# A change to a kernel

A Trainium2 kernel in Tile for eight cores. Each change is traced through the code before it is run; then its result is given, and at the end why.

## The inputs

From the reference program:

~~~python
D_MODEL = 1024
BATCH = 1
SEQ = 128
DEPTH = 1
DEC_BATCH = 1
DEC_SEQ = 1024
PAST_LEN = 128
GRID_W = 64
D_FOURIER = 512
N_FOURIER_GROUPS = 8
FOURIER_GROUP = D_FOURIER // N_FOURIER_GROUPS
D_RWKV = D_MODEL - D_FOURIER
HEAD_SIZE = 64
N_RWKV_HEADS = D_RWKV // HEAD_SIZE
DECAY_LORA = 64
ICLR_LORA = 64
GATE_LORA = 128
D_RWKV_IN = 3 * D_RWKV + 2 * DECAY_LORA + 2 * ICLR_LORA + GATE_LORA
D_IN = D_FOURIER + D_RWKV_IN
D_FF = 2816
N_MOD = 9
RMS_EPS = 1e-6
GN_EPS = 64e-5
kernel_name = 'hybrid_fnet_rwkv7_diffusion_step'
_drawn_inputs = setup_float32
def setup_float32(seed: int = 0) -> dict:
    key = jax.random.key(0)
    ks = jax.random.split(key, 32)
    f32 = jnp.float32
    def nrm(k, shape, s):
        return jax.random.normal(k, shape, f32) * s
    def unif(k, shape, lo, hi):
        return jax.random.uniform(k, shape, f32, lo, hi)
    L = DEPTH
    st_shape = (DEC_BATCH, DEPTH, N_RWKV_HEADS, HEAD_SIZE, HEAD_SIZE)
    return {
        'x_prompt': nrm(ks[0], (BATCH, SEQ, D_MODEL), 1.0),
        'x_sample': nrm(ks[1], (DEC_BATCH, DEC_SEQ, D_MODEL), 1.0),
        'state_fwd': nrm(ks[2], st_shape, 0.5),
        'state_bwd': nrm(ks[3], st_shape, 0.5),
        'c': nrm(ks[4], (DEC_BATCH, D_MODEL), 1.0),
        'c_ctx': nrm(ks[5], (D_MODEL,), 1.0),
        'w_mod': nrm(ks[6], (L, D_MODEL, N_MOD * D_MODEL), 0.5 * D_MODEL ** -0.5),
        'b_mod': nrm(ks[7], (L, N_MOD * D_MODEL), 0.02),
        'norm_g': 1.0 + nrm(ks[8], (L, 3, D_MODEL), 0.05),
        'ffn_w_gate': nrm(ks[9], (L, 2, D_MODEL, D_FF), D_MODEL ** -0.5),
        'ffn_w_up': nrm(ks[10], (L, 2, D_MODEL, D_FF), D_MODEL ** -0.5),
        'ffn_w_down': nrm(ks[11], (L, 2, D_FF, D_MODEL), D_FF ** -0.5),
        'w_in': nrm(ks[12], (L, D_MODEL, D_IN), D_MODEL ** -0.5),
        'shift_mu': unif(ks[13], (L, D_RWKV_IN), 0.2, 0.8),
        'decay_w0': unif(ks[14], (L, 2, D_RWKV), -6.0, -1.0),
        'decay_w2': nrm(ks[15], (L, 2, DECAY_LORA, D_RWKV), 0.5 * DECAY_LORA ** -0.5),
        'iclr_a0': nrm(ks[16], (L, 2, D_RWKV), 0.1),
        'iclr_a2': nrm(ks[17], (L, 2, ICLR_LORA, D_RWKV), 0.5 * ICLR_LORA ** -0.5),
        'gate_g2': nrm(ks[18], (L, GATE_LORA, D_RWKV), GATE_LORA ** -0.5),
        'k_k': 0.85 + nrm(ks[19], (L, D_RWKV), 0.05),
        'k_a': 1.0 + nrm(ks[20], (L, D_RWKV), 0.05),
        'r_k': nrm(ks[21], (L, D_RWKV), 0.1),
        'ln_x_w': 1.0 + nrm(ks[22], (L, D_RWKV), 0.05),
        'ln_x_b': nrm(ks[23], (L, D_RWKV), 0.02),
        'w_out': nrm(ks[24], (L, D_MODEL, D_MODEL), D_MODEL ** -0.5),
        'final_norm': 1.0 + nrm(ks[25], (D_MODEL,), 0.05),
    }
def setup_float32(seed=0):
    import zlib
    import numpy as np
    out = dict(_drawn_inputs(seed))
    spreads = {}
    factors = {'state_fwd': 8.0, 'state_bwd': 8.0, 'ln_x_w': 8.0, 'ln_x_b': 34.479}
    for name, (base, spread) in spreads.items():
        noise = np.random.default_rng([zlib.crc32(name.encode()), seed]).standard_normal(out[name].shape)
        drawn = base * np.exp(spread * noise) if base else spread * noise
        out[name] = jnp.asarray(drawn.astype(out[name].dtype))
    for name, factor in factors.items():
        out[name] = (out[name] * factor).astype(out[name].dtype)
    return out
def setup_inputs():
    return {k: jnp.asarray(v).astype(jnp.bfloat16) for k, v in setup_float32(0).items()}
~~~

## The kernel

This version passes the check below. Parts that the changes do not touch are left out, as marked.

~~~python
import math
import ml_dtypes
import numpy as np
import concourse.bass as bass
from concourse import mybir
from concourse.kernels.custom_comms.mesh import (
    tile_mesh_allgather_device,
    tile_mesh_alltoall_device,
)
_MESH = ("core_a", "core_b", "hbm")
_ALL = [list(range(8))]
ACT = mybir.ActivationFunctionType
ALU = mybir.AluOpType
BF = mybir.dt.bfloat16
F32 = mybir.dt.float32
LAM = math.exp(-0.5)
ND = 1024
NFF = 2816
NM = 22
NRING = 19
def input_shard_spec():
    last2 = (None, _MESH)
    return {
        "x_prompt": (None, _MESH, None),
# ... lines 25 to 32 stand in the diff
        "iclr_a2": (None, None, None, _MESH),
        "gate_g2": (None, None, _MESH),
        "k_k": last2,
        "k_a": last2,
        "r_k": last2,
        "ln_x_w": last2,
        "ln_x_b": last2,
    }
def _consts():
    eye = np.eye(128, dtype=np.float32)
    e64 = np.eye(64, dtype=np.float32)
    z64 = np.zeros((64, 64), np.float32)
    e2 = np.block([[e64, e64], [e64, e64]])
    blk = np.kron(np.eye(2, dtype=np.float32), np.ones((64, 64), np.float32))
    ones = np.full((128, 128), 1.0 / ND, np.float32)
# ... lines 48 to 55 left out
    scan = np.ones((128, 18, 66), np.float32)
    scan[:, :, 0] = 0.0
    cls = f(np.arange(128)[:, None] % 4 == np.arange(4)[None, :])
    parts = [eye, ones, e2, cls, blk, maskx, maskz, i64, -i64, scan.reshape(128, -1)]
    names = ["eye", "ones", "e2", "cls", "blk", "maskx", "maskz", "i64", "ni64", "scan"]
# ... lines 61 to 86 left out
def bc(ap, axis, n):
    a = ap.unsqueeze(axis)
    shape = list(a.shape)
    shape[axis] = n
    return a.to_broadcast(shape)
def kernel(tc, ins, outs):
# ... lines 93 to 97 left out
    from contextlib import ExitStack
    es = ExitStack()
    with es:
        per = es.enter_context(tc.sbuf_pool(name="per", bufs=1))
        ring = es.enter_context(tc.sbuf_pool(name="ring", bufs=NRING))
        tmp = es.enter_context(tc.sbuf_pool(name="tmp", bufs=3))
        pp = es.enter_context(tc.psum_pool(name="pp", bufs=1))
        def sb(shape, dt, name):
            return per.tile(shape, dt, name=name)
        def ps(shape, dt=F32, tag="mm", bufs=4):
            return pp.tile(shape, dt, name=tag, tag=tag, bufs=bufs)
        flip = [0]
        def cp(out, in_, eng=None):
            if eng is None:
                flip[0] ^= 1
                eng = "v" if flip[0] else "s"
            if eng == "v":
                nc.vector.tensor_copy(out, in_)
            elif eng == "s":
                nc.scalar.copy(out, in_)
            else:
                nc.gpsimd.tensor_copy(out, in_)
# ... lines 120 to 126 stand in the diff
            o, w = offs[n]
            return cm[:, o : o + w]
        eye = C_("eye")
        x_in = sb([128, ND], BF, "x_in")
        xp_big = sb([72, ND], BF, "xp_in")
# ... lines 132 to 145 stand in the diff
            dma(out=out, in_=in_)
            if small:
                small.pop(0)()
        def wtile(gate=None):
            w = ring.tile([128, 4096], BF, name="w")
            if gate is not None:
                nc.vector.tensor_copy(
                    w[0:1, :].rearrange("p (q x) -> p q x", q=16)[:, :, 0], bc(gate, 1, 16)
                )
            return w
        def load_cols(src, c0, n, gate=None):
            w = wtile(gate)
            wv = w[:].rearrange("p (k c) -> p k c", k=8)
            s = src.rearrange("(k p) c -> p k c", p=128)
            for h in range(4):
                wdma(
                    out=wv[:, 2 * h : 2 * h + 2, 0:n],
# ... lines 163 to 169 stand in the diff
        nc.gpsimd.memset(a2bd[:], 0.0)
        g2 = sb([128, 64], BF, "g2")
        lnw = sb([128, 64], BF, "lnw")
        lnb = sb([128, 64], BF, "lnb")
        st_in = sb([128, 64], BF, "st_in")
        dft = sb([128, 9, 2, 128], BF, "dft")
        def later(out, in_):
            small.append(lambda: dma(out=out, in_=in_))
        def pair_row(r, a):
# ... lines 179 to 228 stand in the diff
            )
        xT = sb([128, 8, 144], F32, "xT")
        for hf in range(2):
            tp = ps([128, 4, 144], BF)
            for q in range(4):
                k = hf * 4 + q
                nc.tensor.transpose(
                    tp[:, q, 0:128], x_in[:, k * 128 : k * 128 + 128], eye[:]
                )
                nc.tensor.transpose(
# ... lines 239 to 245 stand in the diff
            q = tmp.tile(shape, F32, name=nm + "q", bufs=2)
            nc.vector.tensor_scalar(
                out=y[:].bitcast(I32), in0=x.bitcast(I32), scalar1=-0.5, scalar2=1597463007.0, op0=ALU.mult, op1=ALU.add
            )
            for _ in range(2):
                nc.vector.tensor_tensor(out=q[:], in0=y[:], in1=y[:], op=ALU.mult)
                nc.vector.scalar_tensor_tensor(out=q[:], in0=x, scalar=-0.5, in1=q[:], op0=ALU.mult, op1=ALU.mult)
# ... lines 253 to 287 stand in the diff
            for a, b, s in pieces:
# ... lines 289 to 295 stand in the diff
                )
        def ffn_load(f, gate):
            gs, us, ds = [], [], [None] * 4
            s = ins["ffn_w_down"][0, f].rearrange("(k p) c -> p k c", p=128)
            def down(ks, pairs):
                w = wtile(gate[0])
                out = []
                for j, pr in enumerate(pairs):
                    nk = 16 if ks == 0 else 6
                    wv = w[:, j * 1536 : j * 1536 + nk * 256].rearrange("p (k c) -> p k c", c=256)
                    for h in range(0, nk, 4):
                        e = min(nk, h + 4)
                        wdma(out=wv[:, h:e, :], in_=s[:, ks + h : ks + e, pr * 256 : pr * 256 + 256])
                    out.append(wv)
                return out
            def go():
                for b in range(6):
                    n = 512 if b < 5 else 256
                    for lst, nm in ((gs, "ffn_w_gate"), (us, "ffn_w_up")):
                        g = None if f == 0 and b == 0 and not us and not gs[1:] and nm == "ffn_w_gate" else gate[0]
                        lst.append(load_cols(ins[nm][0, f], 512 * b, n, g))
                        yield
                    if stream_after and b == 1:
                        small.extend(stream_after.pop())
                for p in (0, 2):
                    (lo,) = down(0, [p])
                    yield
                    h0, h1_ = down(16, [p, p + 1])
                    yield
                    (l1,) = down(0, [p + 1])
                    ds[p], ds[p + 1] = (lo, h0), (l1, h1_)
                    yield
            return (gs, us, ds), go()
        def take(gen, n=99):
            for _ in range(n):
                if next(gen, gen) is gen:
                    break
        FULL = [(0, 144, 0)]
        def ffn_up(h, w):
            gs, us, ds = w
            act = tmp.tile([128, NM, 144], BF, name="act", bufs=1)
            split = 3
            gus = [ps([128, 2, 144]) for _ in range(split)]
            def mms(gu, m, a, b):
                for j, wt in enumerate((gs, us)):
                    for k in range(8):
                        mm(
                            gu[:, j, a:b],
                            wt[m // 4][:, k, (m % 4) * 128 : (m % 4) * 128 + 128],
                            h[:, k, a:b],
                            start=(k == 0),
                            stop=(k == 7),
                        )
            def post(gu, m):
                sg = tmp.tile([128, 144], BF, name="sg")
                nc.scalar.activation(sg[:], gu[:, 0, :], ACT.Silu)
                nc.vector.tensor_tensor(out=act[:, m, :], in0=gu[:, 1, :], in1=sg[:], op=ALU.mult)
            for a, b, _ in HALF:
                for m in range(split):
                    mms(gus[m], m, a, b)
                    if a:
                        post(gus[m], m)
            for m in range(split, NM):
                gu = ps([128, 2, 144])
                mms(gu, m, 0, 144)
                post(gu, m)
            return act
        def down_mms(acc, act, ds, m, a, b):
            lo, hi_ = ds[m // 2]
            for k in range(NM):
                wv, kk_ = (lo, k) if k < 16 else (hi_, k - 16)
                mm(
                    acc[:, 0 : b - a],
                    wv[:, kk_, (m % 2) * 128 : (m % 2) * 128 + 128],
                    act[:, k, a:b],
                    start=(k == 0),
# ... lines 372 to 378 stand in the diff
        pair_row(1, ins["iclr_a0"][0:1])
        for q, nm in enumerate(("k_k", "k_a", "r_k")):
            pair_row(2 + q, twice(ins[nm][0:1]))
        for q in range(3):
# ... lines 383 to 388 stand in the diff
            later(a2bd[h, h], ins["iclr_a2"][0, d])
        later(g2[:], ins["gate_g2"][0])
        later(lnw[:], ins["ln_x_w"][0].partition_broadcast(128))
# ... lines 392 to 412 stand in the diff
        nc.vector.tensor_copy(smu[:], VT[:, 62:65])
        nc.vector.tensor_scalar(
            out=smu[0:64, :], in0=VT[0:64, 62:65], scalar1=-1.0, scalar2=1.0, op0=ALU.mult, op1=ALU.add
        )
        sml = sb([128, 3, 7], F32, "sml")
        for q in range(3):
            col = VT[:, 65 + q : 66 + q]
            nc.vector.tensor_scalar(
                out=sml[:, q, 0:1], in0=col, scalar1=-1.0, scalar2=1.0, op0=ALU.mult, op1=ALU.add
            )
            nc.vector.tensor_scalar(out=sml[:, q, 1:5], in0=C_("cls"), scalar1=col, scalar2=None, op0=ALU.mult)
            nc.vector.tensor_tensor(out=sml[:, q, 5:7], in0=sml[:, q, 1:3], in1=sml[:, q, 3:5], op=ALU.add)
            for j in range(7):
                nc.vector.tensor_scalar(
                    out=Dm[:, q, j, :], in0=eye, scalar1=sml[:, q, j : j + 1], scalar2=None, op0=ALU.mult
                )
        for q in range(3):
            nc.vector.tensor_scalar(
                out=Dx[:, q, :], in0=C_("e2"), scalar1=smu[:, q : q + 1], scalar2=None, op0=ALU.mult
            )
        Db = sb([64, 3, 4, 128], BF, "Db")
        smx = sb([64, 3, 4], F32, "smx")
        for q in range(3):
            col = VT[0:64, 62 + q : 63 + q]
            nc.vector.tensor_scalar(
                out=smx[:, q, 0:2], in0=C_("cls")[0:64, 2:4], scalar1=col, scalar2=None, op0=ALU.mult
            )
            nc.vector.scalar_tensor_tensor(
                out=smx[:, q, 2:4], in0=C_("cls")[0:64, 0:2], scalar=col, in1=smx[:, q, 0:2], op0=ALU.mult, op1=ALU.add
            )
            for j in range(4):
                nc.vector.tensor_scalar(
                    out=Db[:, q, j, :], in0=C_("e2")[0:64], scalar1=smx[:, q, j : j + 1], scalar2=None, op0=ALU.mult
                )
        vsc = sb([128, 5], F32, "vsc")
        nc.vector.tensor_scalar(
            out=vsc[:, 0:1], in0=VT[:, 60:61], scalar1=-0.5, scalar2=1.0, op0=ALU.mult, op1=ALU.add
        )
        nc.vector.tensor_scalar(out=vsc[:, 1:2], in0=VT[:, 59:60], scalar1=1024.0, scalar2=None, op0=ALU.mult)
        nc.vector.tensor_scalar(out=vsc[:, 2:4], in0=VT[:, 57:59], scalar1=0.5, scalar2=None, op0=ALU.mult)
        nc.vector.tensor_scalar(out=vsc[:, 4:5], in0=VT[:, 60:61], scalar1=0.5, scalar2=None, op0=ALU.mult)
        g2h = sb([128, 2, 64], BF, "g2h")
        nc.vector.tensor_scalar(out=g2h[:, 0, :], in0=g2[:], scalar1=0.5, scalar2=None, op0=ALU.mult)
# ... lines 456 to 478 stand in the diff
            ap = t[:, o : o + n]
            return ap.rearrange(pat, **kw) if pat else ap
        ch = lambda t, o: sub(t, o, 1152, "p (c x) -> p c x", x=64)
        ch2 = lambda t, o: sub(t, o, 2304, "p (c a x) -> p c a x", a=2, x=64)
        ch3 = lambda t, o: sub(t, o, 3456, "p (c a x) -> p c a x", a=3, x=64)
# ... lines 484 to 513 left out
        hs = slice(64, 128)
# ... lines 515 to 517 left out
        nc.gpsimd.tensor_copy(Bc[:, :, 1, :], bc(C_("ni64"), 1, 18))
        nc.gpsimd.tensor_copy(AR[:, :, 2, :], bc(C_("i64"), 1, 18))
# ... lines 520 to 527 left out
        def shift(X):
            flat = X.rearrange("p r a t -> p (r a t)")
            seg = X.rearrange("p r a t -> p (r a) t")
            def mv(j, step, d, s_, eng):
                eng(out=d[64 + j : 128 : step], in_=s_[j:64:step])
            q0, q1 = nc.sync.dma_start, nc.gpsimd.dma_start
            mv(0, 4, flat[:, 1:3528], flat[:, 0:3527], q0)
            mv(1, 4, flat[:, 0:3527], flat[:, 1:3528], q0)
            mv(2, 4, seg[:, :, 65:129], seg[:, :, 0:64], q0)
            mv(3, 4, seg[:, :, 0:64], seg[:, :, 65:129], q0)
# ... lines 538 to 544 stand in the diff
        cp(sL, pl[:], "v")
        fl = lambda t: t.rearrange("p r a t -> p r (a t)")
        tile_mesh_allgather_device(
            tc, fl(rL), sL.rearrange("p a t -> p (a t)"), "R p f -> S p R f", replica_groups=_ALL
        )
        for i in range(4):
            pr = ps([128, 3, 144])
            for j, w in enumerate((wr, wk, wv_)):
                for k in range(8):
                    mm(pr[:, j, :], w[:, k, i * 128 : i * 128 + 128], h2[:, k, :], start=(k == 0), stop=(k == 7))
            for e in range(2):
                hs = slice(64 * e, 64 * e + 64)
                eng = "v" if e == 0 else "s"
                cp(
# ... lines 559 to 562 left out
                cp(sX[0:64, 2 * i + e, :, 130:146], pr[hs, :, 128:144], eng)
        tile_mesh_alltoall_device(tc, fl(RX[0:64]), fl(sX[0:64]), replica_groups=_ALL)
        shift(RX)
        for i in range(0, 4, 2):
            pr = ps([128, 2, 144])
            for j in range(2):
                for k in range(8):
                    mm(pr[:, j, :], wu[:, k, (i + j) * 128 : (i + j) * 128 + 128], h2[:, k, :], start=(k == 0), stop=(k == 7))
            for e in range(2):
                cp(
# ... lines 573 to 576 left out
        tile_mesh_alltoall_device(tc, rU[0:64], sU[0:64], replica_groups=_ALL)
        gate = RX[64:65, 7, 2, 144:145]
        for hf in range(2):
            nc.vector.tensor_copy(v8[hf][0:1, 0:2049:2048], bc(gate, 1, 2))
            for q in range(2):
                dma(
# ... lines 583 to 585 left out
        nc.vector.tensor_copy(dft[0:1, 0, 0, 0:1], gate)
        dma(out=dft[:].rearrange("p a b c -> p (a b c)"), in_=cdft_d[:, :])
        w_out_t = []
        for hh in range(2):
            w = wtile(gate)
            nc.vector.tensor_copy(
                w[64:65, :].rearrange("p (q x) -> p q x", q=16)[:, :, 0], bc(gate, 1, 16)
            )
            wv2 = w[:].rearrange("p (k c) -> p k c", k=4)
            src = ins["w_out"][0].rearrange("(two r p) c -> two p r c", two=2, p=64)
            for e in range(2):
                for r in range(0, 4, 2):
                    dma(out=wv2[64 * e : 64 * e + 64, r : r + 2, :], in_=src[e, :, 4 * hh + r : 4 * hh + r + 2, :])
            w_out_t.append(wv2)
# ... lines 600 to 605 stand in the diff
            D = [Dm[:, a, j, :] for j in range(7)]
            src = lambda r0, r1, x0, x1: rL[:, r0:r1, a, x0:x1]
            kw = dict(start=False, stop=True, skip_group_check=True)
            for g in range(2):
                P = ps([128, 512], tag=tags[g], bufs=NB[tags[g]])
                Pv = P[:].rearrange("p (r q x) -> p r q x", r=4, q=2)
                R = 4 * g
                mm(P[:].rearrange("p (r t) -> p r t", r=4), D[0], src(R, R + 4, 0, 128), start=True, stop=True)
                s4 = src(R, R + 4, 0, 128).rearrange("p r (q x) -> p r q x", q=2)
                mm(Pv[:, :, :, 1:64], D[1], s4[:, :, :, 0:63], **kw)
                mm(Pv[:, :, :, 0:63], D[2], s4[:, :, :, 1:64], **kw)
                mm(Pv[:, :, 1, :], D[3], src(R, R + 4, 0, 64), **kw)
                lo = 1 if g == 0 else 0
                mm(Pv[:, lo:4, 0, :], D[3], src(R + lo - 1, R + 3, 64, 128), **kw)
                mm(Pv[:, :, 0, :], D[4], src(R, R + 4, 64, 128), **kw)
                hi = 3 if g == 1 else 4
                mm(Pv[:, 0:hi, 1, :], D[4], src(R + 1, R + 1 + hi, 0, 64), **kw)
                yield g, P[:]
            P = ps([128, 128], tag=tags[2], bufs=NB[tags[2]])
            Pv = P[:].rearrange("p (r x) -> p r x", r=8)
            mm(Pv, D[0], src(0, 8, 128, 144), start=True, stop=True)
            mm(Pv[:, :, 1:16], D[5], src(0, 8, 128, 143), **kw)
            mm(Pv[:, 1:8, 0:1], D[5], src(0, 7, 143, 144), **kw)
            mm(Pv[:, :, 0:15], D[6], src(0, 8, 129, 144), **kw)
            mm(Pv[:, 0:7, 15:16], D[6], src(1, 8, 128, 129), **kw)
            yield 2, P[:]
        def mixX(a):
            low = slice(0, 64)
            D = [Db[low, a, j, :] for j in range(4)]
            src = lambda r0, r1, x0, x1: RX[low, r0:r1, a, x0:x1]
            kw = dict(start=False, stop=True, skip_group_check=True)
            for g in range(2):
                P = ps([128, 512])
                Pv = P[:].rearrange("p (r q x) -> p r q x", r=4, q=2)
# ... lines 640 to 642 left out
                mm(Pv[:, lo:4, 0, :], D[0], src(R + lo - 1, R + 3, 65, 129), **kw)
                hi = 3 if g == 1 else 4
                mm(Pv[:, 0:hi, 1, :], D[1], src(R + 1, R + 1 + hi, 0, 64), **kw)
                yield g, P[:]
            P = ps([128, 128])
            Pv = P[:].rearrange("p (r x) -> p r x", r=8)
            mm(P[:], Dx[:, a, :], RX[:, :, a, 130:146], start=True, stop=True)
            mm(Pv[:, 1:8, 0:1], D[2], src(0, 7, 145, 146), **kw)
            mm(Pv[:, 0:7, 15:16], D[3], src(1, 8, 130, 131), **kw)
            yield 2, P[:]
        CG = [(0, 8), (8, 16), (16, 18)]
        HS = [slice(0, 64), slice(64, 128)]
        tt = nc.vector.tensor_tensor
        ET = mybir.EngineType
        def w_mm(g):
# ... lines 658 to 660 left out
            nc.scalar.activation(kdT[:, t0:t1], P[:, 0 : t1 - t0], ACT.Tanh, bias=vsc[:, 2:3], scale=0.5)
# ... lines 662 to 703 left out
        def products(g, P):
            (t0, t1), (c0, c1) = GC[g], CG[g]
            sl = slice(t0, t1)
# ... lines 707 to 715 left out
        order.enter_context(tc.manual_schedule(engines={ET.PE}))
        with tc.manual_schedule(engines={ET.Activation, ET.DVE}):
# ... lines 718 to 765 left out
        for (c0, c1), (t0, t1) in zip(CG, GC):
# ... lines 767 to 772 left out
        for c0 in range(0, 18, 2):
# ... lines 774 to 779 left out
        for c0 in range(0, 18, 4):
# ... lines 781 to 814 left out
        def tr(src, I=I64):
# ... lines 816 to 848 left out
        for c0, c1 in G3:
# ... lines 850 to 909 left out
        for _ in rest:
            pass
        for c0 in [0, 12, 4, 8, 16]:
# ... lines 913 to 926 left out
        for c0 in [0, 12, 4, 8, 16]:
# ... lines 928 to 947 left out
        for _ in per_chunk(nfn, lambda a, b, P: cp(NN[:, a:b], P, "s")):
# ... lines 949 to 987 left out
        chf = pp.tile([128, 8, 64], F32, name="chf")
        chb = pp.tile([128, 8, 64], F32, name="chb")
        yps = pp.tile([128, 8, 64], F32, name="yps")
# ... lines 991 to 1015 left out
        def y_part(R, o, final, first=True):
# ... lines 1017 to 1024 left out
        def y_out(Rs, src):
# ... lines 1026 to 1049 left out
            for p in range(0, n, 2):
# ... lines 1051 to 1058 left out
                if m == 2:
                    a, b = Rs[p : p + 2]
                    cp(sM[64:128, a : b + 1 : b - a, 0:128], tp[64:128], "v" if p else "s")
                else:
                    cp(sM[64:128, :, 128:144], tp[64:128, 0, :].rearrange("p (r x) -> p r x", r=8), "s")
# ... lines 1064 to 1068 left out
        def prompt_end():
            P = ps([64, 128], BF)
            nc.tensor.transpose(P[:], fin[:], eye)
            fst = sb([64, 128], BF, "fst")
            cp(fst[:], P[:], "v")
            fsa = sb([64, 8, 128], BF, "fsa")
            tile_mesh_allgather_device(tc, fsa[:], fst[:], "R p f -> S p R f", replica_groups=_ALL)
            for d in range(2):
                dma(
# ... lines 1078 to 1080 left out
        for i in range(15):
            step(i, 15 - i, False)
            next(four, 0)
            if i == 1:
                step(16, 17, False)
                for R in (3, 4, 2, 5, 1, 6, 0, 7):
                    y_part(R, yps[:, R, :], False, R == 3)
# ... lines 1088 to 1091 left out
            if i == 4:
                prompt_end()
                nc.scalar.activation(dum[:, 0:1], fin[0:1, 0:1], ACT.Silu)
            if i == 5:
                fill.append(y_out([8], [yp8[:]]))
            if i in (9, 11, 13):
                Rs = {9: (3, 4), 11: (2, 5), 13: (1, 6)}[i]
                for R in Rs:
                    y_part(R, yps[:, R, :], True)
                if i < 13:
                    fill.append(y_out(Rs, [yps[:, R, :] for R in Rs]))
            for _ in range(2):
                if fill and next(fill[0], fill) is fill:
                    fill.pop(0)
        for R in (0, 7):
            y_part(R, yps[:, R, :], True)
        for g in fill:
            take(g)
        Rs = (1, 6, 0, 7)
        take(y_out(Rs, [yps[:, R, :] for R in Rs]))
        take(four)
        take(gen2, 3)
        order.close()
        tile_mesh_alltoall_device(tc, rM, sM, replica_groups=_ALL)
        gate2[0] = rM[0:1, 0, 0:1]
        take(gen2)
        h3 = h_tile()
        for hi, (a, b, pieces) in enumerate(HALF):
            for m in range(8):
                acc = ps([128, 72])
                for r in range(8):
                    mm(
                        acc[:],
                        w_out_t[r // 4][:, r % 4, m * 128 : m * 128 + 128],
                        rM[:, r, a:b],
                        start=(r == 0),
# ... lines 1128 to 1134 stand in the diff
            ms = ms[0:72, 0, 0:1]
            op = ps([72, 1024], BF, tag="yps" if hi else "fo", bufs=1)
            t = tmp.tile([128, 8, 72], BF, name="t", bufs=2)
            sqs = []
            def finish(m):
                nc.tensor.transpose(op[:, m * 128 : m * 128 + 128], t[:, m, :], eye[:])
                mm(ms, sqs[m][:], C_("ones")[:, 0:1], start=(m == 0), stop=(m == 7))
            for m in range(8):
                acc = ps([128, 72])
                down_mms(acc, act, w2[2], m, a, b)
                resid_add(m, acc, 2, pieces, a)
                nc.scalar.activation(t[:, m, :], xT[:, m, a:b], ACT.Copy, scale=VT[:, 49 + m : 50 + m])
                sq = tmp.tile([128, 72], BF, name="sqf", bufs=4)
                nc.scalar.square(sq[:], xT[:, m, a:b])
                sqs.append(sq)
# ... lines 1150 to 1153 left out
            me = tmp.tile([72, 2], F32, name="mef", bufs=2)
            nc.vector.tensor_scalar(out=me[:, 0:1], in0=ms, scalar1=1e-6, scalar2=None, op0=ALU.add)
            rs = rsqrt(me[:, 0:1], [72, 1], "fn")
            yS = x_in if hi == 0 else xp_big
            nc.vector.tensor_scalar(out=yS[0:72, 0:512], in0=op[:, 0:512], scalar1=rs[:, 0:1], scalar2=None, op0=ALU.mult)
            nc.scalar.activation(yS[0:72, 512:1024], op[:, 512:1024], ACT.Copy, scale=rs[:, 0:1])
            ys = outs[1][0].rearrange("(r p) c -> p r c", p=128)
            for hf in range(2):
                sl = slice(512 * hf, 512 * hf + 512)
                g = wtile()[0:72, :].rearrange("p (r c) -> p r c", r=8)
                tile_mesh_allgather_device(tc, g, yS[0:72, sl], "R p f -> S p R f", replica_groups=_ALL)
                if hi == 0:
                    dma(out=ys[0:72, :, sl], in_=g)
                else:
                    dma(out=ys[72:128, :, sl], in_=g[0:56])
                    dma(out=outs[0][0].rearrange("(r p) c -> p r c", p=16)[:, :, sl], in_=g[56:72])
~~~

## The check

Each version is built for the chip and then run in the instruction-level simulator with its race detector on. The run must end, and the outputs must be finite and agree with the reference within bounds. A version can fail by a data race, a semaphore race, a deadlock, NaN or inf, wrong values, a read of memory that it has not written, or a refusal by the build. The simulator fills memory that was never written with NaN and refuses most reads of bytes that still belong to an earlier tile. Tile gives a tile its slot at its first write; tiles of one tag take their slots in the order in which the code first writes them, while other ready work may be reordered; a deadlock over slots is found when the kernel is built.

## Change 1, to the kernel above

~~~diff
--- before.py
+++ after.py
@@ -25,8 +25,9 @@
         "x_sample": (None, _MESH, None),
         "state_fwd": (None, None, _MESH, None, None),
         "state_bwd": (None, None, _MESH, None, None),
-        "w_mod": (None, None, _MESH),
-        "b_mod": last2,
+        "c": last2,
+        "c_ctx": (_MESH,),
+        "w_mod": (None, _MESH, None),
         "decay_w0": (None, None, _MESH),
         "decay_w2": (None, None, None, _MESH),
         "iclr_a0": (None, None, _MESH),
@@ -120,7 +121,8 @@
         mm = nc.tensor.matmul
         dma = nc.sync.dma_start
         adma = nc.scalar.dma_start
-        V = sb([57, 128], BF, "V")
+        V = sb([34, 128], BF, "V")
+        V3 = sb([72, 128], BF, "V3")
         V2 = sb([11, 128], BF, "V2")
         cm = sb([128, main_np.shape[1]], BF, "cm")
         def C_(n):
@@ -132,14 +134,14 @@
         xp_in = xp_big[0:16, :]
         def rows(dst, r, n, ap, eng):
             eng(out=dst[r : r + n, :], in_=ap.rearrange("(k p) -> k p", p=128))
-        rows(V, 0, 8, ins["c"][0], adma)
-        rows(V, 8, 8, ins["c_ctx"][:], adma)
+        rows(V, 0, 1, ins["c"][0], adma)
+        rows(V, 1, 1, ins["c_ctx"][:], adma)
         adma(out=cm[:, 0:256], in_=cmain_d[:, 0:256])
         adma(out=x_in[:], in_=ins["x_sample"][0])
         adma(out=xp_in[:], in_=ins["x_prompt"][0])
-        rows(V, 16, 9, ins["b_mod"][0], adma)
-        adma(out=V[25:49, :], in_=ins["norm_g"][0].rearrange("n (k p) -> (n k) p", p=128))
-        rows(V, 49, 8, ins["final_norm"][:], adma)
+        adma(out=V[2:26, :], in_=ins["norm_g"][0].rearrange("n (k p) -> (n k) p", p=128))
+        rows(V, 26, 8, ins["final_norm"][:], adma)
+        rows(V3, 0, 72, ins["b_mod"][0], adma)
         small = []
         stream_after = []
         def wdma(out, in_):
@@ -163,7 +165,26 @@
                     in_=s[:, 2 * h : 2 * h + 2, c0 : c0 + n],
                 )
             return wv
-        wm = [load_cols(ins["w_mod"][0], 384 * b, 384) for b in range(3)]
+        def wm_load(w, c0, n):
+            for e in range(0, n, 1792):
+                x = min(1792, n - e)
+                dma(out=w[:, e : e + x], in_=ins["w_mod"][0][:, c0 + e : c0 + e + x])
+        wm = [wtile() for _ in range(3)]
+        wm_load(wm[0], 0, 2048)
+        pid = nc.sync.partition_id()
+        wg, wup, wd = [wtile() for _ in range(3)]
+        def gated(w, gate):
+            nc.vector.tensor_copy(
+                w[0:1, :].rearrange("p (q x) -> p q x", q=16)[:, :, 0], bc(gate, 1, 16)
+            )
+        w1v = []
+        for w, nm in ((wg, "ffn_w_gate"), (wup, "ffn_w_up")):
+            v = w[:, 0:2816].rearrange("p (k c) -> p k c", k=8)
+            src = ins[nm][0, 0].rearrange("(k p) c -> p k c", p=128)
+            for h in (0, 4):
+                dma(out=v[:, h : h + 4, :], in_=src[:, h : h + 4, bass.ds(pid * 352, 352)])
+            w1v.append(v)
+        KD = [128, 128, 96]
         w2bd = sb([128, 128], BF, "w2bd")
         a2bd = sb([128, 128], BF, "a2bd")
         nc.gpsimd.memset(w2bd[:], 0.0)
@@ -179,50 +200,55 @@
             later(V2[r : r + 1, :].rearrange("p (a x) -> p a x", a=2), a)
         def twice(a):
             return bc(a, 1, 2)
-        nc.scalar.activation(V[0:16, :], V[0:16, :], ACT.Silu)
-        vt_ps = ps([128, 57], BF)
-        nc.tensor.transpose(vt_ps[:], V[:], eye[0:57, 0:57])
+        nc.scalar.activation(V[0:2, :], V[0:2, :], ACT.Silu)
+        first = ExitStack()
+        first.enter_context(tc.manual_schedule(engines={mybir.EngineType.PE}))
+        vt_ps = ps([128, 34], BF)
+        nc.tensor.transpose(vt_ps[:], V[:], eye[0:34, 0:34])
         VT = sb([128, 68], F32, "VT")
-        sc = sb([128, 16], BF, "sc")
-        nc.vector.tensor_copy(sc[:], vt_ps[:, 0:16])
-        nc.vector.tensor_copy(VT[:, 0:57], vt_ps[:])
-        scv = sc[:].rearrange("p (b k) -> p b k", b=2)
-        mps = ps([128, 9, 2])
-        for j in range(9):
-            for k in range(8):
-                mm(
-                    mps[:, j, :],
-                    wm[j // 3][:, k, (j % 3) * 128 : (j % 3) * 128 + 128],
-                    scv[:, :, k],
-                    start=(k == 0),
-                    stop=(k == 7),
-                )
-        modl = sb([128, 18], F32, "modl")
-        nc.vector.tensor_tensor(
-            out=modl[:].rearrange("p (j b) -> p j b", b=2),
-            in0=mps[:],
-            in1=bc(VT[:, 16:25], 2, 2),
-            op=ALU.add,
-        )
-        moda = sb([128, 8, 18], F32, "moda")
-        tile_mesh_allgather_device(
-            tc, moda[:], modl[:], "R p f -> S p R f", replica_groups=_ALL
-        )
-        mod = moda[:].rearrange("p r (j b) -> p (r j) b", b=2)
-        gsc = sb([128, 3, 8, 2], F32, "gsc")
-        gg = sb([128, 3, 8, 2], F32, "gg")
-        for n in range(3):
+        sc = sb([128, 2], BF, "sc")
+        nc.vector.tensor_copy(sc[:], vt_ps[:, 0:2])
+        nc.vector.tensor_copy(VT[:, 25:57], vt_ps[:, 2:34])
+        scr = tmp.tile([128, NM, 144], BF, name="act", bufs=1)[:].rearrange("p m t -> p (m t)")
+        ma1 = scr[:, 0:512].bitcast(F32).rearrange("p (r f) -> p r f", r=8)
+        mp1 = scr[:, 512:576].bitcast(F32)
+        rtmp = scr[:, 576:1344].bitcast(F32).rearrange("p (k t) -> p k t", k=8)
+        ma2 = wm[0][:, 2048:3840].bitcast(F32).rearrange("p (r f) -> p r f", r=8)
+        mp2 = wm[0][:, 3840:4064].bitcast(F32)
+        mod1 = sb([128, 16, 2], F32, "mod1")
+        mod2 = sb([128, 56, 2], F32, "mod2")
+        bm = sb([128, 72], F32, "bm")
+        def mod_part(srcs, mp, ma, mod, b0):
+            P = ps([128, 112])
+            j = 0
+            for w, n in srcs:
+                for e in range(0, n, 128):
+                    mm(P[:, 2 * j : 2 * j + 2], w[:, e : e + 128], sc[:], start=True, stop=True)
+                    j += 1
+            nc.vector.tensor_copy(mp, P[:, 0 : 2 * j])
+            tile_mesh_allgather_device(tc, ma, mp, "R p f -> S p R f", replica_groups=_ALL)
+            m2 = mod[:].rearrange("p j b -> p (j b)")
+            nc.vector.tensor_reduce(
+                out=m2, in_=ma.rearrange("p r f -> p f r"), axis=mybir.AxisListType.X, op=ALU.add
+            )
+            nc.vector.tensor_tensor(out=mod[:], in0=mod[:], in1=bc(bm[:, b0 : b0 + j], 2, 2), op=ALU.add)
+        def mods(b0, b1):
+            return mod1[:, b0:b1, :] if b1 <= 16 else mod2[:, b0 - 16 : b1 - 16, :]
+        gsc = [sb([128, 8, 2], F32, f"gsc{n}") for n in range(3)]
+        gg = [sb([128, 8, 2], F32, f"gg{n}") for n in range(3)]
+        def mk_gsc(n):
             nc.vector.scalar_tensor_tensor(
-                out=gsc[:, n],
-                in0=mod[:, (3 * n + 1) * 8 : (3 * n + 2) * 8, :],
+                out=gsc[n][:],
+                in0=mods((3 * n + 1) * 8, (3 * n + 2) * 8),
                 scalar=1.0,
                 in1=bc(VT[:, 25 + 8 * n : 33 + 8 * n], 2, 2),
                 op0=ALU.add,
                 op1=ALU.mult,
             )
+        def mk_gg(n):
             nc.vector.tensor_scalar(
-                out=gg[:, n],
-                in0=mod[:, (3 * n + 2) * 8 : (3 * n + 3) * 8, :],
+                out=gg[n][:],
+                in0=mods((3 * n + 2) * 8, (3 * n + 3) * 8),
                 scalar1=(1.0 if n == 1 else 0.5),
                 scalar2=None,
                 op0=ALU.mult,
@@ -239,7 +265,13 @@
                     tp[:, q, 128:144], xp_in[:, k * 128 : k * 128 + 128], eye[0:16, 0:16]
                 )
             cp(xT[:, hf * 4 : hf * 4 + 4, :], tp[:])
+        mod_part([(wm[0], 2048)], mp1, ma1, mod1, 0)
+        bm_ps = ps([128, 72], BF)
+        nc.tensor.transpose(bm_ps[:], V3[:], eye[0:72, 0:72])
+        nc.vector.tensor_copy(bm[:], bm_ps[:])
+        mk_gsc(0)
         HALF = [(0, 72, [(0, 72, 0)]), (72, 144, [(72, 128, 0), (128, 144, 1)])]
+        THIRD = [(0, 48, [(0, 48, 0)]), (48, 96, [(48, 96, 0)]), (96, 144, [(96, 128, 0), (128, 144, 1)])]
         I32 = mybir.dt.int32
         def rsqrt(x, shape, nm):
             y = tmp.tile(shape, F32, name=nm + "y", bufs=2)
@@ -253,35 +285,36 @@
                 nc.vector.scalar_tensor_tensor(out=y[:], in0=q[:], scalar=1.5, in1=y[:], op0=ALU.add, op1=ALU.mult)
             return y
         rms_tiles = {}
-        def rms_half(hi):
-            a, b, _ = HALF[hi]
-            ms = ps([128, 72])
-            for k in range(0, 8, 2):
-                sq = tmp.tile([128, 2, 72], BF, name="sq")
-                nc.scalar.square(sq[:], xT[:, k : k + 2, a:b])
-                for e in range(2):
-                    mm(ms[:], C_("ones"), sq[:, e, :], start=(k + e == 0), stop=(k + e == 7))
+        def rms(a, b):
+            n = b - a
+            ms = ps([128, 72])[:, 0:n]
+            for k in range(0, 8, 4):
+                sq = tmp.tile([128, 4, 72], BF, name="sq", bufs=2)[:, :, 0:n]
+                if k:
+                    nc.vector.tensor_tensor(out=sq, in0=xT[:, k : k + 4, a:b], in1=xT[:, k : k + 4, a:b], op=ALU.mult)
+                else:
+                    nc.scalar.square(sq, xT[:, k : k + 4, a:b])
+                for e in range(4):
+                    mm(ms, C_("ones"), sq[:, e, :], start=(k + e == 0), stop=(k + e == 7))
             me = tmp.tile([128, 72], F32, name="me", bufs=2)
-            nc.vector.tensor_scalar(out=me[:], in0=ms[:], scalar1=1e-6, scalar2=None, op0=ALU.add)
-            rs = rsqrt(me[:], [128, 72], "rs")
-            t = tmp.tile([128, 8, 72], BF, name="t", bufs=2)
+            nc.vector.tensor_scalar(out=me[:, 0:n], in0=ms, scalar1=1e-6, scalar2=None, op0=ALU.add)
+            rs = rsqrt(me[:, 0:n], [128, n], f"rs{n}")
+            t = tmp.tile([128, 8, 72], BF, name="t", bufs=2)[:, :, 0:n]
             for k in (0, 4):
                 nc.vector.tensor_tensor(
                     out=t[:, k : k + 4], in0=xT[:, k : k + 4, a:b], in1=bc(rs[:], 1, 4), op=ALU.mult
                 )
             return t
-        def norm_half(n, h, hi):
-            t = rms_half(hi)
-            o = HALF[hi][0]
+        def norm(n, h, a, b, pieces):
+            t = rms(a, b)
             for k in range(8):
-                for a, b, s in HALF[hi][2]:
-                    sca, shi = gsc[:, n, k, s : s + 1], mod[:, 3 * n * 8 + k, s : s + 1]
+                for x, y, s in pieces:
+                    sca, shi = gsc[n][:, k, s : s + 1], mods(3 * n * 8 + k, 3 * n * 8 + k + 1)[:, 0, s : s + 1]
+                    o, i = h[:, k, x - a : y - a], t[:, k, x - a : y - a]
                     if k % 3 != 2:
-                        nc.vector.tensor_scalar(
-                            out=h[:, k, a:b], in0=t[:, k, a - o : b - o], scalar1=sca, scalar2=shi, op0=ALU.mult, op1=ALU.add
-                        )
+                        nc.vector.tensor_scalar(out=o, in0=i, scalar1=sca, scalar2=shi, op0=ALU.mult, op1=ALU.add)
                     else:
-                        nc.scalar.activation(h[:, k, a:b], t[:, k, a - o : b - o], ACT.Identity, bias=shi, scale=sca)
+                        nc.scalar.activation(o, i, ACT.Identity, bias=shi, scale=sca)
         def h_tile():
             return tmp.tile([128, 8, 144], BF, name="h", bufs=1)
         def resid_add(m, acc, n, pieces, o):
@@ -289,7 +322,7 @@
                 nc.vector.scalar_tensor_tensor(
                     out=xT[:, m, a:b],
                     in0=acc[:, a - o : b - o],
-                    scalar=gg[:, n, m, s : s + 1],
+                    scalar=gg[n][:, m, s : s + 1],
                     in1=xT[:, m, a:b],
                     op0=ALU.mult,
                     op1=ALU.add,
@@ -372,7 +405,6 @@
                     stop=(k == NM - 1),
                 )
         mu = ins["shift_mu"]
-        pid = nc.sync.partition_id()
         later(cm[:, 256:1024], cmain_d[:, 256:1024])
         later(cm[:, 1024:], cmain_d[:, 1024:])
         pair_row(0, ins["decay_w0"][0:1])
@@ -383,6 +415,40 @@
             pair_row(5 + q, twice(mu[0:1, bass.ds(pid * 64 + 512 * q, 64)]))
         for q in range(3):
             later(V2[8 + q : 9 + q, :], mu[0:1, 1536 + 128 * q : 1664 + 128 * q])
+        h1 = h_tile()
+        hv = [
+            h1[:].rearrange("p k t -> p (k t)")[:, 384 * c : 384 * c + 384].rearrange("p (k t) -> p k t", k=8)
+            for c in range(3)
+        ]
+        v8_384 = lambda w: w[:, 0:3072].rearrange("p (r f) -> p r f", r=8)
+        hg = [v8_384(wtile()) for _ in range(3)]
+        actt = wtile()
+        actc = [actt[:, 1152 * c : 1152 * c + 1152].rearrange("p (m t) -> p m t", m=3) for c in range(3)]
+        snd = [v8_384(wtile()) for _ in range(3)]
+        rcv = [v8_384(wtile()) for _ in range(3)]
+        for c, (a, b, pieces) in enumerate(THIRD):
+            norm(0, hv[c], a, b, pieces)
+            tile_mesh_allgather_device(
+                tc, hg[c], hv[c].rearrange("p k t -> p (k t)"), "R p f -> S p R f", replica_groups=_ALL
+            )
+        gated(wd, mod1[0:1, 0, 0:1])
+        for k, n in enumerate(KD):
+            dma(
+                out=wd[0:n, 1024 * k : 1024 * k + 1024],
+                in_=ins["ffn_w_down"][0, 0][bass.ds(pid * 352 + 128 * k, n), :],
+            )
+        gated(wm[1], mod1[0:1, 0, 0:1])
+        wm_load(wm[1], 2048, 3584)
+        gated(wm[2], hg[0][0:1, 7, 383:384])
+        wm_load(wm[2], 5632, 3584)
+        win = ins["w_in"][0]
+        wL = load_cols(win, 2048, 384, hg[1][0:1, 7, 383:384])
+        wr = load_cols(win, 512, 512, hg[2][0:1, 7, 383:384])
+        wk = load_cols(win, 1024, 512, actc[0][0:1, 2, 383:384])
+        while small:
+            small.pop(0)()
+        wv_ = load_cols(win, 1536, 512, actc[1][0:1, 1, 383:384])
+        wu = load_cols(win, 0, 512, rcv[0][0:1, 7, 383:384])
         for d in range(2):
             h = slice(64 * d, 64 * d + 64)
             later(w2bd[h, h], ins["decay_w2"][0, d])
@@ -392,21 +458,74 @@
         later(lnb[:], ins["ln_x_b"][0].partition_broadcast(128))
         later(st_in[0:64], ins["state_fwd"][0, 0, 0])
         later(st_in[64:128], ins["state_bwd"][0, 0, 0])
-        hold, small[:] = small[:], []
-        stream_after.append(hold)
-        w1, gen = ffn_load(0, [modl[0:1, 0:1]])
-        take(gen)
         while small:
             small.pop(0)()
-        h1 = h_tile()
-        for hi in range(2):
-            norm_half(0, h1, hi)
-        act = ffn_up(h1, w1)
+        def gate_up(c):
+            for m in range(3):
+                n = KD[m]
+                gu = [ps([128, 384]) for _ in range(2)]
+                for j in range(2):
+                    for k in range(8):
+                        mm(
+                            gu[j][0:n, :].rearrange("p (r t) -> p r t", r=8),
+                            w1v[j][:, k, 128 * m : 128 * m + n],
+                            hg[c][:, :, 48 * k : 48 * k + 48],
+                            start=(k == 0),
+                            stop=(k == 7),
+                        )
+                sg = tmp.tile([128, 384], BF, name="sg1", bufs=2)
+                nc.scalar.activation(sg[0:n], gu[0][0:n, :], ACT.Silu)
+                nc.vector.tensor_tensor(out=actc[c][0:n, m, :], in0=gu[1][0:n, :], in1=sg[0:n], op=ALU.mult)
+        def down1(c):
+            for m in range(8):
+                acc = ps([128, 384])
+                for k, n in enumerate(KD):
+                    mm(
+                        acc[:],
+                        wd[0:n, 1024 * k + 128 * m : 1024 * k + 128 * m + 128],
+                        actc[c][0:n, k, :],
+                        start=(k == 0),
+                        stop=(k == 2),
+                    )
+                cp(snd[c][:, :, 48 * m : 48 * m + 48], acc[:].rearrange("p (r t) -> p r t", r=8), "v" if m % 2 else "s")
+            tile_mesh_alltoall_device(tc, rcv[c], snd[c], replica_groups=_ALL)
+        def collect(c):
+            P = ps([128, 384], tag=("chf", "chb", "yps")[c], bufs=1)
+            for r in range(8):
+                mm(P[:], eye, rcv[c][:, r, :], start=(r == 0), stop=(r == 7))
+            Pv = P[:].rearrange("p (k t) -> p k t", k=8)
+            a, b, pieces = THIRD[c]
+            for x, y, e in pieces:
+                sl = slice(x - a, y - a)
+                nc.vector.tensor_tensor(
+                    out=rtmp[:, :, sl], in0=Pv[:, :, sl], in1=bc(gg[0][:, :, e], 2, y - x), op=ALU.mult
+                )
+            nc.vector.tensor_tensor(out=xT[:, :, a:b], in0=xT[:, :, a:b], in1=rtmp, op=ALU.add)
+        gate_up(0)
+        mod_part([(wm[1], 3584), (wm[2], 3584)], mp2, ma2, mod2, 16)
+        for n in range(3):
+            mk_gg(n)
+            if n:
+                mk_gsc(n)
+        gate_up(1)
+        down1(0)
         vt_ps = ps([128, 11], BF)
         nc.tensor.transpose(vt_ps[:], V2[:], eye[0:11, 0:11])
         nc.vector.tensor_copy(VT[:, 57:68], vt_ps[:])
+        gate_up(2)
+        down1(1)
+        collect(0)
+        down1(2)
+        collect(1)
+        h2 = h_tile()
+        for c in range(2):
+            a, b, pieces = THIRD[c]
+            norm(1, h2[:, :, a:b], a, b, pieces)
+        collect(2)
+        a, b, pieces = THIRD[2]
+        norm(1, h2[:, :, a:b], a, b, pieces)
         dum = sb([1, 2], F32, "dum")
-        nc.scalar.activation(dum[:, 0:1], act[0:1, NM - 1, 143:144], ACT.Exp)
+        nc.scalar.activation(dum[:, 0:1], actc[2][0:1, 2, 383:384], ACT.Exp)
         Dm = sb([128, 3, 7, 128], BF, "Dm")
         Dx = sb([128, 3, 128], BF, "Dx")
         smu = sb([128, 3], F32, "smu")
@@ -456,23 +575,6 @@
         nc.vector.tensor_scalar(out=g2h[:, 1, :], in0=g2[:], scalar1=512.0, scalar2=None, op0=ALU.mult)
         rkb = sb([128, 1], BF, "rkb")
         nc.vector.tensor_copy(rkb[:], VT[:, 61:62])
-        for m in range(6):
-            acc = ps([128, 144])
-            down_mms(acc, act, w1[2], m, 0, 144)
-            resid_add(m, acc, 0, HALF[0][2] + HALF[1][2], 0)
-        h2 = h_tile()
-        for hi, (a, b, pieces) in enumerate(HALF):
-            for m in (6, 7):
-                acc = ps([128, 72])
-                down_mms(acc, act, w1[2], m, a, b)
-                resid_add(m, acc, 0, pieces, a)
-            norm_half(1, h2, hi)
-        win = ins["w_in"][0]
-        wL = load_cols(win, 2048, 384)
-        wr = load_cols(win, 512, 512)
-        wk = load_cols(win, 1024, 512)
-        wv_ = load_cols(win, 1536, 512)
-        wu = load_cols(win, 0, 512)
         Z9, Z10, Z6, Z4, v8a, v8b, Z5, Z2, Z1, Z3, Z8, Z7, Z11, Z12, Z22 = [wtile() for _ in range(15)]
         v8 = [v8a, v8b]
         def sub(t, o, n, pat=None, **kw):
@@ -538,7 +640,7 @@
             mv(2, 4, seg[:, :, 131:146], seg[:, :, 130:145], q1)
             mv(3, 4, seg[:, :, 130:145], seg[:, :, 131:146], q1)
         pl = ps([128, 3, 144])
-        for a, b, _ in HALF:
+        for a, b in ((0, 96), (96, 144)):
             for q in range(3):
                 for k in range(8):
                     mm(pl[:, q, a:b], wL[:, k, q * 128 : q * 128 + 128], h2[:, k, a:b], start=(k == 0), stop=(k == 7))
@@ -600,6 +702,7 @@
         gate2 = [gate]
         w2, gen2 = ffn_load(1, gate2)
         take(gen2, 2)
+        first.close()
         GC = [(0, 512), (512, 1024), (1024, 1152)]
         NB = {"mm": 4, "chf": 1, "chb": 1, "yps": 1}
         def mixL(a, tags=("mm", "mm", "mm")):
@@ -1128,7 +1231,7 @@
                         stop=(r == 7),
                     )
                 resid_add(m, acc, 1, pieces, a)
-            norm_half(2, h3, hi)
+            norm(2, h3[:, :, a:b], a, b, pieces)
         act = ffn_up(h3, w2)
         for hi, (a, b, pieces) in enumerate(HALF):
             ms = pp.tile([128, 8, 64], F32, name="chf" if hi else "chb")
~~~

### Trace

1. The hunks in order.
 - Shard spec: `c`, `c_ctx` and the rows of `w_mod` are sharded; `b_mod` is now whole.
 - `V` becomes 34 rows, and `V3` of 72 rows takes `b_mod`.
 - Ring tag `w`: `wm` is three tiles loaded by `wm_load`, with `wg`, `wup`, `wd` and the helper `gated` added; `pid` moves earlier.
 - Modulation: `mod_part` with partial products, an allgather and a reduction; `scr` in tag `act`; `gsc` and `gg` become lists; a manual PE order named `first` opens.
 - `rms`, `norm` and `THIRD` replace the half versions.
 - `h1`, `hv`, `hg`, `actt`, `actc`, `snd`, `rcv` appear, followed by gated loads of `wd`, `wm[1]`, `wm[2]`, `wL`, `wr`, `wk`, `wv_`, `wu`.
 - `gate_up`, `down1` and `collect` replace the first FFN; `collect` uses PSUM tags `chf`, `chb`, `yps`.
 - The old FFN and the old `win` loads go; the `pl` loop is split at column 96; `first.close()` is added; `norm(2, ...)` is called per half.

2. Vectors. `c` has 1024/8 = 128 values per core, so `rows(V, 0, 1, ...)` and `rows(V, 1, 1, ...)` fill rows 0 and 1. `norm_g` fills 2 to 25, `final_norm` 26 to 33: all 34 rows exist before the transpose. `VT[:, 25:57]` takes columns 2:34, so norm gains sit at 25 to 48 and the final norm at 49 to 56, as `mk_gsc` and the tail read them. `b_mod` is 9216 = 72 x 128, matching `V3`. Columns 0:25 of `VT` are no longer written; the printed readers start at 25. This closes.

3. Modulation, first part: 2048/128 = 16 products of two columns, 32 fp32 in `P`. `mp1` is `scr[:, 512:576]`, 64 bf16 or 32 fp32. `ma1` is 512 bf16, 256 fp32 = 8 x 32. Second part: 3584 x 2 / 128 = 56, giving 112 fp32; `mp2` is 3840:4064, 224 bf16, and `ma2` is 2048:3840, 896 fp32 = 8 x 112. Do the views in `wm[0]` overlap its weights? The weights end at column 2048. Each product has `start=True, stop=True` on its own columns, so a cleared bank bit harms no open sum; the Trainium skill's PSUM page states that clearing touches bits and not data. Both parts fit.

4. `gated(wm[1], ...)` writes row 0 at columns 0, 256, ..., 3840, and the load then covers 0:3584. The mod products read only below 3584. For `wd`, the third block loads 96 rows, and `down1` reads `wd[0:n]` with n = 96 there. `actc[c][0:n, 2, :]` is likewise written and read on 96 partitions. No unwritten bytes from partial tiles here.

5. `norm` in thirds. `hv[c]` holds 8 x 48 = 384 columns at 384c; c = 2 ends at 1152 = 8 x 144, inside `h1`. With THIRD[2], x - a gives 0:32 and 32:48, inside the third. `rms` tiles `rs48` and `rs72` have separate names by width. `h2` shares tag `h` with bufs=1 and is first written after the allgathers that read `hv`, so its slot waits for them. The views hold.

6. The gated loads come next, each traced for who writes the gate byte earlier in the code. `load_cols` calls `wtile(gate)`, which at once issues `nc.vector.tensor_copy(w[0:1, :]..., bc(gate, 1, 16))`. A gate is therefore a real VectorE read at that position in the program.
 - `gated(wm[2], hg[0][0:1, 7, 383:384])`: the allgather into `hg[0]` is in the loop above. Written.
 - `wL` reads `hg[1]`, `wr` reads `hg[2]`: same loop. Written.
 - `wk = load_cols(win, 1024, 512, actc[0][0:1, 2, 383:384])`: the byte lies in `actt` at column 0*1152 + 2*384 + 383 = 1151 of row 0. Who writes it?

7. Writers of `actt` are sought among the printed lines. `actt = wtile()` passes no gate, so it writes nothing. The one writer is in `gate_up`: `nc.vector.tensor_tensor(out=actc[c][0:n, m, :], ...)`. `gate_up` is defined after the `wk` line and first called as `gate_up(0)` later still, after the second `while small` loop. The `def` does not run its body. No line between `actt = wtile()` and the `wk` load writes `actt`.

8. Could dependency tracking put the read behind the later write? Tile derives read-after-write order from earlier accesses in the traced program; a later write to a byte already read becomes a write-after-read, which places `gate_up(0)` behind the copy and not before it. `first` fixes the order of PE alone and does not move DVE work ahead. So the copy reads `actt` before its first write, when the tile has not had a slot from any write. Whatever bytes it addresses are unwritten by this tile: NaN fill or an earlier tile's data.

9. Two more lines have the same shape. `wv_` reads `actc[1][0:1, 1, 383:384]`, column 1152 + 384 + 383 = 1919 of `actt`, written only by `gate_up(1)`. `wu` reads `rcv[0][0:1, 7, 383:384]`, written only by the alltoall in `down1(0)`, also called afterwards. The DMA of each weight covers the gate copy's bytes in row 0 later, so a value NaN would be overwritten; the read itself remains.

10. Remaining places, briefly. Ring first writes in code order: `wm[0]`, `wg`, `wup`, `hg` x3, `wd`, `wm[1]`, `wm[2]`, `wL`, `wr`, `wk`, `wv_`, `wu` make 14; then `actt`, `snd[0]`, `rcv[0]`, `snd[1]`, `rcv[1]` make 19. `snd[2]` is the 20th and can take the slot of `wm[0]`, whose last reader is the second `mod_part`; `rcv[2]` can take that of `wg`, last read in `gate_up(2)`, earlier in PE order. No cycle appears from this count. `collect` sums eight blocks in a [128, 384] fp32 tile, 1536 bytes, one bank, and `rtmp` is 384 fp32 as its slice 576:1344 gives. VectorE reads one PSUM input there.

11. Weighing. The `wk` gate is a certain read before write on every schedule, repeated by `wv_` and `wu`. A build refusal over a tile with no slot is the nearest rival, though no printed rule states one. The forecast is a read of memory that has not been written, met first at the gate copy for `wk`.

Verdict before the run: it reads memory that it has not written, or goes out of bounds (chance of passing: 5 in 100).

### Result

The version read memory that it had not written, or went out of bounds.

~~~text
concourse.bass_interp.WorkerFailure: Worker process crashed during simulation: 1 (exit code 1), 2 (exit code 1), 3 (exit code 1), 4 (exit code 1), 6 (exit code 1), 7 (exit code 1), 8 (exit code 1)
Worker 1 raised RuntimeError: Attempt to read data for sbuf tensor bm_155 (id: 30) accessed memory that's uninitialized
(The other workers' errors are in this exception's `raised`, and on stderr.)
~~~

## Trying a fix

Worker 1 reports a read of unwritten bytes in SBUF tensor `bm_155` (id 30), the tile named `bm`; the other failed workers' texts are not shown. The change calls `mod_part([(wm[0], 2048)], mp1, ma1, mod1, 0)` first. Its last line adds `bc(bm[:, b0 : b0 + j], 2, 2)`, columns 0 to 15. Only the following `nc.vector.tensor_copy(bm[:], bm_ps[:])` writes `bm`, so no dependency holds the add back. The transpose and copy must precede the call. The same slip stands in the gates of `wk`, `wv_` and `wu`: steps 6 to 9 show them reading `actc[0]`, `actc[1]` and `rcv[0]` before any writer. They need a byte already written; `hg[2]`, which gates `wr`, is one and leaves the order of ring writes alone.

~~~diff
--- before.py
+++ after.py
@@ -266,8 +266,8 @@
                 )
             cp(xT[:, hf * 4 : hf * 4 + 4, :], tp[:])
-        mod_part([(wm[0], 2048)], mp1, ma1, mod1, 0)
         bm_ps = ps([128, 72], BF)
         nc.tensor.transpose(bm_ps[:], V3[:], eye[0:72, 0:72])
         nc.vector.tensor_copy(bm[:], bm_ps[:])
+        mod_part([(wm[0], 2048)], mp1, ma1, mod1, 0)
         mk_gsc(0)
         HALF = [(0, 72, [(0, 72, 0)]), (72, 144, [(72, 128, 0), (128, 144, 1)])]
@@ -445,9 +445,9 @@
         wL = load_cols(win, 2048, 384, hg[1][0:1, 7, 383:384])
         wr = load_cols(win, 512, 512, hg[2][0:1, 7, 383:384])
-        wk = load_cols(win, 1024, 512, actc[0][0:1, 2, 383:384])
+        wk = load_cols(win, 1024, 512, hg[2][0:1, 7, 383:384])
         while small:
             small.pop(0)()
-        wv_ = load_cols(win, 1536, 512, actc[1][0:1, 1, 383:384])
-        wu = load_cols(win, 0, 512, rcv[0][0:1, 7, 383:384])
+        wv_ = load_cols(win, 1536, 512, hg[2][0:1, 7, 383:384])
+        wu = load_cols(win, 0, 512, hg[2][0:1, 7, 383:384])
         for d in range(2):
             h = slice(64 * d, 64 * d + 64)
~~~

Every column of `bm` now has its write before both `mod_part` calls, and the three gates read a gathered tile. The PE order gains no cycle, since the transpose needs only `V3` and `eye`. Fourteen ring tiles precede `actt`, and the twentieth, `snd[2]`, can take a slot freed after the second `mod_part`. The left-out lines and the new collectives, which the early crash kept from running, are the remaining risk; a pass is somewhat likelier than not. Chance of passing: 66 in 100.

The patched version passed the check.

The patched version passes, so the `bm` read is cured; the passing run contains both hunks, and no run tested the gate hunk alone or reported its fault. It was not run on a chip. The patch gives up the intended staging of `wk`, `wv_` and `wu` behind `actc[0]`, `actc[1]` and `rcv[0]`, which gates read before those writes could not give. The forecast's "kept from running" is too wide: the first `mod_part` gathers before it reads `bm`.

## Why change 1 failed

A dependency goes from an earlier traced write to a later read; a write traced after the read is only ordered behind it. The refusal of unwritten memory comes from the check, the order from the code. Before the change, `nc.vector.tensor_copy(VT[:, 0:57], vt_ps[:])` preceded the bias add, and the `win` loads had no gate.

A chip would add whatever SBUF held into `mod1`, which feeds `gsc[0]` and the shift of `norm(0, ...)`; the gate copies would carry junk that the weight loads overwrite.

The trace in hindsight. The outcome was reached by a wrong cause: steps 6 and 7 settled on the `wk` gate, while the message names `bm`, read earlier in the code. The gates are second faults by the code, though no run reported them; the patched version points all three at `hg[2]`.

Step 3 checked `P`, `mp1`, `ma1`, `ma2` and `mp2`, but not the `bm` operand, and closed with "Both parts fit". Step 11 is false in "met first at the gate copy for `wk`": the `bm` add comes first in the code and in the message.

Step 10's count of 14 distinct tiles holds, 3 + 3 + 3 + 5. The version also got past the build, where a deadlock over slots would have been found.

To carry over. When a change wraps work in a helper that runs at its call, list every operand in the helper's body, closed-over tiles included, and find a write of each that is traced before its first read, whether inside the helper or before the call; do the same for a gate byte that a load reads.
